# A change to a kernel

A Trainium2 kernel in raw Bass. Each change is traced through the code before it is run; then its result is given, and at the end why.

## The inputs

From the reference program:

~~~python
D_MODEL = 1024
BATCH = 1
SEQ = 1024
DEPTH = 2
GRID_W = 64
CTX_LEN = 256
HEAD_DIM = 64
ROPE_THETA = 10000.0
EPS = 1e-6
ATTN_SCALE = HEAD_DIM ** -0.5
Q_BLOCK = 128
ATT_WIDTH = D_MODEL // 2
ATT_HEADS = ATT_WIDTH // HEAD_DIM
ATT_KV_HEADS = ATT_HEADS // 4
ATT_GROUP = ATT_HEADS // ATT_KV_HEADS
ATT_KV_WIDTH = ATT_KV_HEADS * HEAD_DIM
POOL_WINDOWS = (2, 4, 8, 16)
POOL_WIDTH = D_MODEL // 4
POOL_GROUP_DIM = POOL_WIDTH // len(POOL_WINDOWS)
NA_WIDTH = D_MODEL // 4
NA_HEADS = NA_WIDTH // HEAD_DIM
NA_KH_MAX = 8
NA_KW = 16
MIX_WIDTH = ATT_WIDTH + POOL_WIDTH + NA_WIDTH
IN_SPLITS = (ATT_WIDTH, ATT_KV_WIDTH, ATT_KV_WIDTH, ATT_WIDTH,
             POOL_WIDTH, POOL_WIDTH,
             NA_WIDTH, NA_WIDTH, NA_WIDTH, NA_WIDTH)
IN_OFFSETS = tuple(int(o) for o in np.cumsum((0,) + IN_SPLITS))
IN_WIDTH = IN_OFFSETS[-1]
SPLIT_POINTS = IN_OFFSETS[1:-1]
DEPTH_2 = 1
CHUNK = 64
PLE_DIM = 256
FOX_HEADS = 8
FOX_HEAD_DIM = 64
RWKV_HEADS = 8
DECAY_LORA = 64
def setup_inputs(seed=0):
    out = dict(first_inputs(seed))
    for name, value in second_inputs(seed + 1).items():
        if name != "x":
            out[name + "_2"] = value
    return out
def setup_inputs(seed=0):
    import zlib
    import numpy as np
    out = dict(_drawn_inputs(seed))
    spreads = {}
    factors = {'att_q_gain': 8.0,
     'att_k_gain': 8.0,
     'pool_scale': 3.705,
     'na_q_gain': 8.0,
     'na_k_gain': 8.0,
     'na_rpb': 8.0,
     'k_k_2': 3.84,
     'gn_g_2': 4.255,
     'gn_b_2': 22.029,
     'g_ple_2': 200.0,
     'g_ffn_2': 3.304,
     'conv_b_2': 3.218,
     'p_2': 8.0,
     'w_ple_gate_2': 8.0,
     'w_ple_up_2': 8.0}
    for name, (base, spread) in spreads.items():
        noise = np.random.default_rng([zlib.crc32(name.encode()), seed]).standard_normal(out[name].shape)
        drawn = base * np.exp(spread * noise) if base else spread * noise
        out[name] = __import__('jax').numpy.asarray(drawn.astype(out[name].dtype))
    for name, factor in factors.items():
        out[name] = (out[name] * factor).astype(out[name].dtype)
    return out
~~~

## The kernel

This version passes the check below. Parts that the changes do not touch are left out, as marked.

~~~python
from contextlib import ExitStack
import concourse.bass as bass
import numpy as np
from concourse import mybir
ACT = mybir.ActivationFunctionType
ALU = mybir.AluOpType
AX_X = mybir.AxisListType.X
F32 = mybir.dt.float32
F32R = mybir.dt.float32r
P = 128
D = 1024
KD = D // P
# ... lines 13 to 19 left out
BANK = 512
# ... lines 21 to 28 left out
CHUNK = 64
# ... lines 30 to 32 left out
FOX_TILES = 4
C_LOW = 32
R_TILES = 4
# ... lines 36 to 40 left out
DECAY_RATE = float(np.exp(-0.5))
def constants():
# ... lines 43 to 78 left out
    heads = FOX_TILES * 2
    minus_row = np.zeros((P, heads * P), np.float32)
    for part in (0, C_LOW):
        minus_row[part:part + heads] = np.kron(-np.eye(heads), np.ones((1, P)))
# ... lines 83 to 93 left out
        self.eng, self.sem, self.n = eng, sem, 0
# ... lines 95 to 110 left out
    def sem(self, name):
        self.names += 1
        self.semaphores.append(self.nc.alloc_semaphore(f"{name}_{self.names}"))
        return self.semaphores[-1]
# ... lines 115 to 165 left out
MAIN = [(0, BANK), (BANK, BANK)]
# ... lines 167 to 169 left out
def gemm_store(pg, w_of, n, rhs, z, chunks, nk=KD, func=None):
# ... lines 171 to 193 left out
def gemm_gate(pg, w_of, n, rhs, y, y0, chunks, func=ACT.Silu):
# ... lines 195 to 227 left out
def gemm_residual(pg, w_of, n, rhs, x, parts, nk):
    nc = pg.nc
    chunks = BOTH if len(parts) == 2 else MAIN
    with ExitStack() as st:
        w = Weights(pg, st, nk)
        acc_ready, acc_free = pg.sem("acc_ready"), pg.sem("acc_free")
        with nc.Block() as block:
# ... lines 235 to 244 left out
            def _(dve):
                dve.sem_inc(acc_free, 2)
                with dve.Fori(0, n // 2) as i:
                    for b in range(2):
                        dve.wait_ge(acc_ready, 2 * i + b + 3)
                        for c0, cn, scale in parts:
                            tile = flat(x[:, bass.ds(2 * i + b, 1), c0:c0 + cn])
                            s = 1.0 if scale is None else scale(2 * i + b)
# ... lines 253 to 255 left out
def feature_norm(pg, cn, x, h, width, parts):
    nc = pg.nc
    chunks = [c for c in BOTH if c[0] < width]
    with ExitStack() as st:
# ... lines 260 to 266 left out
        with nc.Block() as block:
            @block.scalar
            def _(act):
# ... lines 270 to 275 left out
                for k in range(KD):
                    act.wait_ge(scaled, len(parts) * (k + 1))
                    for c0, cw, a, shift in parts:
                        cols = slice(c0, c0 + cw)
                        nc.scalar.activation(hi[:, k, cols], u[:, k % 2, cols], ACT.Identity,
                                             bias=0.0 if shift is None else shift(k)).then_inc(rounded, 1)
# ... lines 282 to 290 left out
            def _(dve):
                dve.wait_ge(rms_ready, 1)
                nc.vector.reciprocal(rstd[:], rstd[:]).then_inc(inv_ready, 1)
# ... lines 294 to 299 left out
                def part(k):
                    dve.wait_ge(rounded, len(parts) * (k + 1))
                    for c0, cw, a, shift in parts:
                        cols = slice(c0, c0 + cw)
                        nc.vector.scalar_tensor_tensor(lo[:, k, cols], u[:, k % 2, cols], 0.0 if shift is None else shift(k),
# ... lines 305 to 312 left out
def part_tiles(pg, tiles, dst, loads=()):
# ... lines 314 to 335 left out
def head_norm(pg, cn, jobs, width, rope):
# ... lines 337 to 339 left out
    with ExitStack() as st:
# ... lines 341 to 346 left out
        with nc.Block() as block:
# ... lines 348 to 381 left out
            def _(dve):
                step = Counter(dve, own)
                for j, (z, gain) in enumerate(jobs):
                    dve.wait_ge(rms_ready, j + 1)
                    step.done(nc.vector.reciprocal(rstd[:, j % 2], rstd[:, j % 2]))
                    nc.vector.scalar_tensor_tensor(z[:, 0:width], z[:, 0:width], gain, rstd[:, j % 2],
                                                   ALU.mult, ALU.mult).then_inc(normed, 1)
                    if rope:
                        dve.wait_ge(rot_ready, j + 1)
                        nc.vector.tensor_tensor(turned[:], flat(pg.aux[:]), cn["sin"][:], ALU.mult).then_inc(rot_used, 1)
                        step.done(nc.vector.tensor_tensor(z[:, 0:SEQ], z[:, 0:SEQ], cn["cos"][:], ALU.mult))
                        dve.wait_ge(rot_used, j + 1)
                        step.done(nc.vector.tensor_tensor(z[:, 0:SEQ], z[:, 0:SEQ], turned[:], ALU.add))
def to_token_major(pg, cn, jobs):
    nc = pg.nc
    groups = [jobs[i:i + 4] for i in range(0, len(jobs), 4)]
    turned, copied = pg.sem("turned"), pg.sem("copied")
    with nc.Block() as block:
        @block.tensor
        def _(pe):
            for g, group in enumerate(groups):
                if g >= 2:
                    pe.wait_ge(copied, sum(map(len, groups[:g - 1])))
                for j, (src, dst) in enumerate(group):
                    mm = nc.tensor.transpose(pg.aux[:, g % 2, j * P:(j + 1) * P], src, cn["ident"][:])
                mm.then_inc(turned, 1)
        @block.vector
        def _(dve):
            for g, group in enumerate(groups):
                dve.wait_ge(turned, g + 1)
                for j, (src, dst) in enumerate(group):
                    nc.vector.tensor_copy(dst, pg.aux[:, g % 2, j * P:(j + 1) * P]).then_inc(copied, 1)
def values_by_token(pg, cn, jobs):
    nc = pg.nc
    turned, rounded, parted = pg.sem("turned"), pg.sem("rounded"), pg.sem("parted")
    with nc.Block() as block:
        def bank(j):
            tiles, hi, lo = jobs[j]
            return pg.aux[:, j % 2, 0:len(tiles) * P].rearrange("p (i a n) -> p i a n", a=2, n=HD)
        @block.tensor
        def _(pe):
            for j, (tiles, hi, lo) in enumerate(jobs):
                if j >= 2:
                    pe.wait_ge(parted, j - 1)
                for i, tile in enumerate(tiles):
                    mm = nc.tensor.transpose(pg.aux[:, j % 2, i * P:(i + 1) * P], tile, cn["ident"][:])
                mm.then_inc(turned, 1)
        @block.scalar
        def _(act):
            for j, (tiles, hi, lo) in enumerate(jobs):
                act.wait_ge(turned, j + 1)
                nc.scalar.copy(hi, bank(j)).then_inc(rounded, 1)
        @block.vector
        def _(dve):
            for j, (tiles, hi, lo) in enumerate(jobs):
                dve.wait_ge(rounded, j + 1)
                nc.vector.tensor_tensor(lo, bank(j), full(hi), ALU.subtract).then_inc(parted, 1)
            dve.wait_ge(parted, len(jobs))
class Head:
    def __init__(self, q, maxima, blocks, out, sums, v_hi, v_lo, k=None, keys=None, bias=None, ones_first=False):
        self.q, self.k, self.keys, self.maxima, self.blocks, self.out, self.sums = q, k, keys, maxima, blocks, out, sums
        self.v_hi, self.v_lo, self.bias = v_hi, v_lo, bias
        self.out_rows, self.sum_rows = (slice(HD, P), slice(0, HD)) if ones_first else (slice(0, HD), slice(HD, P))
def softmax_attention(pg, cn, heads, q_cols, mask=None):
    nc = pg.nc
    n = len(heads)
    own_keys = heads[0].k is not None
    exps, first_exp, blocks, first_max = [], [0], [], [0]
    for h, head in enumerate(heads):
        for q0, qn, tiles in head.blocks:
            blocks.append((len(exps), len(exps) + len(tiles) - 1, h, q0, qn))
            for t, skip, masked in tiles:
                exps.append((h, len(blocks) - 1, t, q0, qn, skip, masked))
        first_exp.append(len(exps))
        first_max.append(first_max[-1] + len(head.maxima))
    lag = 3
    order = [("prep", 0)] + [("max", 0, i) for i in range(len(heads[0].maxima))] + [("row", 0)]
    for h in range(n):
        count, more, done = first_exp[h + 1] - first_exp[h], len(heads[h + 1].maxima) if h + 1 < n else 0, 0
        begin, end = min(4, count // 3), count - 3
# ... lines 462 to 475 stand in the diff
        return blocks[blk][2] // 2 * per_head + blk % per_head
    with ExitStack() as st:
        qs, q2 = (pg.sbuf(st, k, [P, 2, q_cols], F32R) for k in ("q_both_parts", "q_and_shift"))
        if own_keys:
            ks, k2 = (pg.sbuf(st, k, [P, 2, SEQ], F32R) for k in ("k_twice", "k_rest_and_one"))
        probs = pg.sbuf(st, "probs", [P, 2, BANK])
        p_hi, p_lo = pg.sbuf(st, "probs_hi", [P, 4, BANK], F32R), pg.sbuf(st, "probs_lo", [P, 3, BANK], F32R)
        neg_max = pg.sbuf(st, "neg_max", [P, 2, TOK // P], F32R)
        cleared, q_rounded, q_parted = pg.sem("cleared"), pg.sem("q_rounded"), pg.sem("q_parted")
        k_rounded, k_parted = pg.sem("k_rounded"), pg.sem("k_parted")
# ... lines 486 to 492 stand in the diff
        def other(h):
            return slice((h + 1) % 2 * HD, ((h + 1) % 2 + 1) * HD)
        def keys(h):
            return (ks[:, h % 2, :], k2[:, h % 2, :]) if own_keys else heads[h].keys
        def score_tile(e):
            h, blk, t, q0, qn, skip, masked = exps[e]
            return pg.acc[:, 1, e % 3 * BANK + skip:e % 3 * BANK + qn]
        with nc.Block() as block:
            @block.tensor
            def _(pe):
                def maximum(h, i):
                    q0, pieces = heads[h].maxima[i]
                    if i == 0:
                        pe.wait_ge(q_rounded, 2 * h + 1)
                        if own_keys:
                            pe.wait_ge(k_rounded, 2 * h + 2)
                        if h >= 1:
                            pe.wait_ge(row_copied, h)
                    if first_max[h] + i >= 1:
                        pe.wait_ge(max_done, first_max[h] + i)
                    col = 0
                    for c0, cw, further in pieces:
                        out = pg.acc[:, 0, col:col + cw]
                        mm = nc.tensor.matmul(out, qs[half(h), h % 2, q0:q0 + P], keys(h)[0][half(h), c0:c0 + cw],
                                              start=True, stop=not further)
                        for j, (lhs, rhs, f0) in enumerate(further):
                            mm = nc.tensor.matmul(out[:, f0:f0 + rhs.shape[-1]], lhs, rhs, start=False, stop=j == len(further) - 1)
                        col += cw
                    mm.then_inc(max_scored, 1)
                def row(h):
                    pe.wait_ge(max_done, first_max[h + 1])
                    for i, (q0, pieces) in enumerate(heads[h].maxima):
                        mm = nc.tensor.matmul(pg.acc[0:1, 0, q0:q0 + P], neg_max[:, h % 2, i:i + 1], cn["ident_r"][:],
                                              start=True, stop=True)
                    mm.then_inc(row_made, 1)
                def scores(e):
                    h, blk, t, q0, qn, skip, masked = exps[e]
                    if e == first_exp[h]:
                        pe.wait_ge(q_rounded, 2 * h + 2)
                        pe.wait_ge(q_parted, h + 1)
                        pe.wait_ge(row_copied, h + 1)
                        if own_keys:
                            pe.wait_ge(k_parted, h + 1)
                    if e >= 3:
                        pe.wait_ge(exp_done, 2 * (e - 2))
                    out, at, cols = score_tile(e), slice(t * P, (t + 1) * P), slice(q0 + skip, q0 + qn)
                    twice, rest = keys(h)
                    nc.tensor.matmul(out, twice[:, at], qs[:, h % 2, cols], start=True, stop=False)
                    mm = nc.tensor.matmul(out, rest[:, at], q2[:, h % 2, cols], start=False, stop=not masked)
                    if masked:
                        mm = nc.tensor.matmul(out[:, 0:P], cn["ident_r"][:], mask, start=False, stop=True)
                    mm.then_inc(scored, 1)
                def values(e):
                    h, blk, t, q0, qn, skip, masked = exps[e]
                    first, last, _, _, _ = blocks[blk]
                    pe.wait_ge(p_parted, e + 1)
                    if e == first and blk >= 2:
                        pe.wait_ge(out_copied, 2 * (blk - 1))
                    cols = slice(skip, qn)
                    out, ph, pl = pg.aux[:, blk % 2, cols], p_hi[:, e % 4, cols], p_lo[:, e % 3, cols]
                    head = heads[h]
                    nc.tensor.matmul(out, head.v_hi(t), ph, start=e == first, stop=False)
                    nc.tensor.matmul(out, head.v_lo(t), ph, start=False, stop=False)
                    nc.tensor.matmul(out, head.v_hi(t), pl, start=False, stop=e == last).then_inc(added, 1)
                pe.wait_ge(cleared, 1)
                for kind, j, *i in order:
                    if kind == "max":
                        maximum(j, *i)
                    elif kind == "row":
                        row(j)
                    elif kind == "exp":
                        if j < len(exps):
                            scores(j)
                        if 0 <= j - lag < len(exps):
                            values(j - lag)
            @block.scalar
            def _(act):
                def copy_out(blk):
                    first, last, h, q0, qn = blocks[blk]
                    act.wait_ge(added, last + 1)
                    if h >= 2:
                        act.wait_ge(divided, pairs_before(blk) - per_head + 1)
                    if own_keys and h % 2 == 0:
                        act.wait_ge(k_parted, h + 2)
                    nc.scalar.copy(heads[h].sums[half(h), q0:q0 + qn], pg.aux[heads[h].sum_rows, blk % 2, 0:qn]).then_inc(out_copied, 1)
                    nc.scalar.copy(heads[h].out[half(h), q0:q0 + qn], pg.aux[heads[h].out_rows, blk % 2, 0:qn]).then_inc(out_copied, 1)
                for kind, j, *i in order:
                    if kind == "exp" and j >= len(exps):
                        if j - lag - 1 in last_of:
                            copy_out(last_of[j - lag - 1])
                    elif kind == "exp":
                        h, blk, t, q0, qn, skip, masked = exps[j]
                        bias = heads[h].bias(t) if heads[h].bias else 0.0
                        act.wait_ge(scored, j + 1)
                        if j >= 4:
                            act.wait_ge(added, j - 3)
                        nc.scalar.activation(p_hi[:, j % 4, skip:qn], score_tile(j), ACT.Exp, bias=bias).then_inc(exp_done, 1)
                        if j >= 2:
                            act.wait_ge(p_parted, j - 1)
                        nc.scalar.activation(probs[:, j % 2, skip:qn], score_tile(j), ACT.Exp, bias=bias).then_inc(exp_done, 1)
                        if j - lag - 1 in last_of:
                            copy_out(last_of[j - lag - 1])
            @block.vector
            def _(dve):
                step = Counter(dve, own)
                def prep(h):
                    if h >= 2:
                        dve.wait_ge(scored, first_exp[h - 1])
                    head, b, cols = heads[h], h % 2, slice(0, heads[h].q.shape[-1])
                    nc.vector.tensor_copy(qs[half(h), b, cols], head.q).then_inc(q_rounded, 1)
                    if own_keys:
                        for rows in (half(h), other(h)):
                            nc.vector.tensor_copy(ks[rows, b, :], head.k).then_inc(k_rounded, 1)
                    nc.vector.tensor_copy(q2[0:HD, b, cols], head.q).then_inc(q_rounded, 1)
                    dve.wait_ge(q_rounded, 2 * h + 1)
                    nc.vector.tensor_tensor(qs[other(h), b, cols], head.q, full(qs[half(h), b, cols]), ALU.subtract).then_inc(q_parted, 1)
                    if own_keys:
                        dve.wait_ge(k_rounded, 2 * h + 1)
                        nc.vector.tensor_tensor(k2[0:HD, b, :], head.k, full(ks[half(h), b, :]), ALU.subtract).then_inc(k_parted, 1)
                def copy_row(h):
                    dve.wait_ge(row_made, h + 1)
                    cols = slice(0, heads[h].q.shape[-1])
                    nc.vector.tensor_copy(q2[HD:HD + 1, h % 2, cols], pg.acc[0:1, 0, cols]).then_inc(row_copied, 1)
                def maximum(h, i):
                    if i == 0 and h >= 2:
                        dve.wait_ge(row_made, h - 1)
                    width = sum(cw for c0, cw, further in heads[h].maxima[i][1])
# ... lines 620 to 630 stand in the diff
                    step.done(nc.vector.memset(full(k2[HD:HD + 1]), 1.0))
                dve.sem_inc(cleared, 1)
                for kind, j, *i in order:
                    if kind == "prep":
                        prep(j)
                    elif kind == "max":
                        maximum(j, *i)
# ... lines 638 to 646 stand in the diff
                    h, blk, t, q0, qn, skip, masked = exps[e]
                    cols = slice(skip, qn)
                    pool.wait_ge(exp_done, 2 * e + 2)
                    if e >= 3:
                        pool.wait_ge(added, e - 2)
                    nc.gpsimd.tensor_tensor(p_lo[:, e % 3, cols], probs[:, e % 2, cols], full(p_hi[:, e % 4, cols]),
# ... lines 653 to 666 stand in the diff
def part_keys(pg, k, twice, rest):
    nc = pg.nc
    n = k.shape[0] // HD
    rounded, parted, cleared = pg.sem("rounded"), pg.sem("parted"), pg.sem("cleared")
    with nc.Block() as block:
        @block.scalar
        def _(act):
            for i in range(n):
                for half in range(2):
                    nc.scalar.copy(twice[half * HD:(half + 1) * HD, i, :], k[i * HD:(i + 1) * HD]).then_inc(rounded, 1)
            act.wait_ge(rounded, 2 * n)
        @block.vector
        def _(dve):
            nc.vector.memset(full(rest[HD:P]), 0.0).then_inc(cleared, 1)
            dve.wait_ge(cleared, 1)
            nc.vector.memset(full(rest[HD:HD + 1]), 1.0).then_inc(cleared, 1)
            for i in range(n):
                dve.wait_ge(rounded, 2 * i + 2)
                nc.vector.tensor_tensor(rest[0:HD, i, :], k[i * HD:(i + 1) * HD], full(twice[i * HD:(i + 1) * HD, i, :]),
                                        ALU.subtract).then_inc(parted, 1)
            dve.wait_ge(parted, n)
            dve.wait_ge(cleared, 2)
def set_middles(pg, v_hi, v_lo):
    done = pg.sem("middles_set")
    with pg.nc.Block() as block:
        @block.vector
        def _(dve):
            for v, value in ((v_hi, 1.0), (v_lo, 0.0)):
                middle = v.rearrange("p t (i a n) -> p t i a n", a=3, n=HD)[:, :, :, 1, :]
                pg.nc.vector.memset(full(middle), value).then_inc(done, 1)
            dve.wait_ge(done, 2)
def beside_middle(v, t, head):
    c0 = head // 2 * 3 * HD + head % 2 * HD
    return v[:, t, c0:c0 + 2 * HD]
def around_middle(v):
    return v.rearrange("p t (i a n) -> p t i a n", a=3, n=HD)[:, :, :, 0::2, :]
def attention(pg, cn, units, groups, cols, tiles, span):
    nc = pg.nc
    n = len(units)
    group_of, slot_of, first_turn = {}, {}, [0]
    for g, (u0, count, dst) in enumerate(groups):
        for u in range(u0, u0 + count):
            group_of[u], slot_of[u] = g, u - u0
    for u in range(n):
        first_turn.append(first_turn[-1] + (len(units[u][3]) + 3) // 4)
    with ExitStack() as st:
        probs = pg.sbuf(st, "probs", [P, 2, cols])
        probs_t = pg.sbuf(st, "probs_t", [P, 2, tiles, span * P])
        neg_max = pg.sbuf(st, "neg_max", [P, 2])
        sums = pg.sbuf(st, "sums", [P, 2])
        inv_sums = pg.sbuf(st, "inv_sums", [P, 2])
        turn, value = pg.aux[:, 0, :], pg.aux[:, 1, :]
        scores_ready, max_ready, exp_done = pg.sem("scores_ready"), pg.sem("max_ready"), pg.sem("exp_done")
        inv_ready, probs_ready = pg.sem("inv_ready"), pg.sem("probs_ready")
        turned, turn_copied = pg.sem("turned"), pg.sem("turn_copied")
        out_ready, out_copied, own = pg.sem("out_ready"), pg.sem("out_copied"), pg.sem("dve_step")
        with nc.Block() as block:
            @block.tensor
            def _(pe):
                def score_piece(u, i):
                    pieces = units[u][0]
                    c0, cw, products = pieces[i]
                    if i == 0 and u >= 2:
                        pe.wait_ge(exp_done, u - 1)
                    for j, (lhs, rhs) in enumerate(products):
                        mm = nc.tensor.matmul(pg.acc[:, u % 2, c0:c0 + cw], lhs, rhs, start=(j == 0),
                                              stop=(j == len(products) - 1))
                    if i == len(pieces) - 1:
                        mm.then_inc(scores_ready, 1)
                def turn_group(v, i):
                    if i == 0:
                        pe.wait_ge(probs_ready, v + 1)
                    t = first_turn[v] + i
                    if t >= 1:
                        pe.wait_ge(turn_copied, t)
                    for j in range(4 * i, min(4 * i + 4, len(units[v][3]))):
                        mm = nc.tensor.transpose(turn[:, (j % 4) * P:(j % 4 + 1) * P],
                                                 probs[:, v % 2, j * P:(j + 1) * P], cn["ident"][:])
                    mm.then_inc(turned, 1)
                def values(g):
# ... lines 747 to 749 left out
                    if g >= 1:
                        pe.wait_ge(out_copied, g)
# ... lines 752 to 769 left out
            def _(dve):
# ... lines 771 to 779 left out
                def invert(u):
                    dve.wait_ge(exp_done, u + 1)
                    nc.vector.reciprocal(inv_sums[:, u % 2:u % 2 + 1], sums[:, u % 2:u % 2 + 1]).then_inc(inv_ready, 1)
# ... lines 783 to 790 left out
                for u in range(n + 2):
# ... lines 792 to 794 left out
                    if 0 <= u - 1 < n:
                        invert(u - 1)
# ... lines 797 to 802 left out
            def _(act):
                for u in range(n + 2):
                    v = u - 2
                    if u < n:
# ... lines 807 to 810 left out
                        nc.scalar.activation(probs[:, u % 2, 0:width], pg.acc[:, u % 2, 0:width], ACT.Exp,
                                             bias=neg_max[:, u % 2:u % 2 + 1],
                                             accum_out=sums[:, u % 2:u % 2 + 1]).then_inc(exp_done, 1)
                    if v >= 0 and slot_of[v] == groups[group_of[v]][1] - 1:
                        g = group_of[v]
                        act.wait_ge(out_ready, g + 1)
                        nc.scalar.copy(groups[g][2], value[0:HD, 0:groups[g][1] * P]).then_inc(out_copied, 1)
# ... lines 818 to 825 left out
    nc, I = pg.nc, pg.ins
# ... lines 827 to 879 left out
    nc, I = pg.nc, pg.ins
# ... lines 881 to 944 left out
    nc, I = pg.nc, pg.ins
# ... lines 946 to 997 left out
    nc, I = pg.nc, pg.ins
# ... lines 999 to 1028 left out
def mixers(pg, cn, l, feats, st):
    nc, I = pg.nc, pg.ins
# ... lines 1031 to 1035 left out
    with ExitStack() as att:
# ... lines 1037 to 1055 left out
        def query_head(h):
            lo, kv = h % 2 * HD, h // 4
            maxima = [(qb * P, [(c0, cw, []) for c0, cw in BOTH]) for qb in range(SEQ // P)]
            blocks = [(q0, BANK, [(t, 0, False) for t in range(n_tiles)]) for q0, _ in MAIN]
            if q_ctx:
                maxima += [(SEQ + qb * P, [(SEQ, CTX, [])]) for qb in range(q_ctx)]
                blocks.append((SEQ, CTX, [(t, 0, False) for t in range(SEQ // P, n_tiles)]))
            return Head(z[lo:lo + HD, h // 2, 0:SEQ + q_ctx * P], maxima, blocks, att_mix[:, h // 2, :],
# ... lines 1064 to 1066 left out
        softmax_attention(pg, cn, [query_head(h) for h in range(8)], SEQ + q_ctx * P)
# ... lines 1068 to 1118 left out
def add_tiles(pg, dst, src):
    added = pg.sem("added")
    with pg.nc.Block() as block:
        @block.vector
        def _(dve):
            n = dst.shape[1]
            for k in range(n):
                pg.nc.vector.tensor_tensor(dst[:, k, :], dst[:, k, :], src[:, k, :], ALU.add).then_inc(added, 1)
            dve.wait_ge(added, n)
# ... lines 1128 to 1253 left out
    nc, I = pg.nc, pg.ins
# ... lines 1255 to 1310 left out
def forgetting_attention(pg, cn, h, yT):
    nc, I = pg.nc, pg.ins
    n_heads, n_tiles = FOX_TILES * 2, SEQ // P
    with ExitStack() as st:
# ... lines 1315 to 1340 left out
        def forgetting_head(i):
# ... lines 1342 to 1352 left out
            blocks = [(q0, BANK, [(t, max(0, t * P - q0), t * P >= q0) for t in range((q0 + BANK) // P)]) for q0, _ in MAIN]
            return Head(q[lo:lo + HD, i // 2, :], maxima, blocks, yT[:, i // 2, :], k[:, i // 2, :], lambda t: beside_middle(v_hi, t, i),
                        lambda t: beside_middle(v_lo, t, i), k=k[lo:lo + HD, i // 2, :],
                        bias=lambda t: minus_c[:, t, i:i + 1], ones_first=i % 2 == 1)
        softmax_attention(pg, cn, [forgetting_head(i) for i in range(n_heads)], SEQ, mask=causal[:, 1, :])
# ... lines 1358 to 1365 left out
def rwkv_prepare(pg, cn, z, cols, a_in, b_in, bonus, end_decay):
    nc, I = pg.nc, pg.ins
    with ExitStack() as st:
        lora = pg.sbuf(st, "lora", [P, R_TILES * P])
        running = pg.sbuf(st, "running", [P, SEQ])
        sig, total, before, inv, cur, prev, rate, kk, sq = (
            pg.sbuf(st, k, [P, SEQ]) for k in ("sig", "total", "before", "inv_decay", "decay", "prev_decay", "rate", "kk", "sq"))
# ... lines 1373 to 1377 left out
        with nc.Block() as block:
# ... lines 1379 to 1427 left out
            def _(dve):
# ... lines 1429 to 1431 left out
                for p in range(R_TILES):
# ... lines 1433 to 1447 left out
                    step.done(nc.vector.reciprocal(sq[:], sq[:]))
# ... lines 1449 to 1459 left out
def rwkv_scan(pg, cn, z, a_in, b_in, end_decay):
    nc, I = pg.nc, pg.ins
# ... lines 1462 to 1470 left out
    order = [(0, s, None) for s in inner_steps]
    for t in range(n_tiles):
        if t + 1 < n_tiles:
            done = 0
            for i, s in enumerate(inner_steps):
                order.append((t + 1, s, None))
                while done < len(outer_steps) and (done + 1) * Q <= (i + 1) * len(outer_steps):
                    order.append((t, None, outer_steps[done]))
                    done += 1
        else:
            order += [(t, None, s) for s in outer_steps]
    with ExitStack() as st:
# ... lines 1483 to 1510 left out
        with nc.Block() as block:
# ... lines 1512 to 1517 left out
            def _(pe):
                def inner(t, s):
                    q = t * Q + at[s]
                    dst, heads = region[q % 2], by_head[q % 2]
                    if q >= 2:
                        pe.wait_ge(used, q - 1)
                    if s in (AB, AK, RB, RK):
                        lhs, rhs = {AB: (b_of, a_of), AK: (k_of, a_of), RB: (b_of, r_of), RK: (k_of, r_of)}[s]
                        for h in range(H):
                            mm = nc.tensor.matmul(heads[:, slot(h)], lhs(h, t), rhs(h, t), start=True, stop=True)
# ... lines 1528 to 1535 left out
                    elif s == FIRST:
                        pe.wait_ge(level_ready, t * LEVELS + 1)
                        for h in range(H):
                            mm = nc.tensor.matmul(heads[:, h], level_t[:, t * LEVELS % 2, h, :], cn["ident"][:], start=True, stop=True)
                    else:
# ... lines 1541 to 1550 left out
                        for h in range(H):
# ... lines 1552 to 1554 left out
                            mm = nc.tensor.matmul(heads[:, h], lhs, rhs, start=True, stop=True)
# ... lines 1556 to 1604 left out
                for t, s_in, s_out in order:
                    if s_in is not None:
# ... lines 1607 to 1610 left out
            def _(dve):
# ... lines 1612 to 1616 left out
                def inner(t, s):
                    q, b = t * Q + at[s], t % 2
                    src, heads = region[q % 2], by_head[q % 2]
                    dve.wait_ge(made, q + 1)
                    if s == AB:
                        op = tt(ab_t[:], heads, across(masks["strict"][:]), ALU.mult)
                    elif s in (AK, RB, RK):
# ... lines 1624 to 1626 left out
                        op = tt(dst[:, b], heads, across(masks[m][:]), ALU.mult)
# ... lines 1628 to 1631 left out
                    elif s == FIRST:
                        op = tt(inv[:], heads, across(cn["ident"][:]), ALU.add)
                    elif s[0] == "g":
                        op = nc.vector.tensor_copy(g_sb[:], heads)
                    elif s[0] == "t":
                        op = tt(inv[:], inv[:], heads, ALU.add)
                    else:
                        op = tt(inv_t[:, b], inv_t[:, b], heads, ALU.add)
                    op.then_inc(used, 1)
                def outer(t, ci, s):
                    n = 2 * t + ci
                    if s == 3:
# ... lines 1644 to 1646 left out
                        sums = ps_s.rearrange("p (a n) -> p a n", a=R_TILES)
                        step.done(tt(state[0:HD, :, 0:HD], state[0:HD, :, 0:HD], sums[0:HD, :, 0:HD], ALU.add))
                        step.done(tt(state[HD:P, :, HD:P], state[HD:P, :, HD:P], sums[HD:P, :, HD:P], ALU.add))
                        tt(state[:], state[:], end_decay[:, :, n:n + 1].to_broadcast([P, R_TILES, P]), ALU.mult).then_inc(state_ready, 1)
                for t, s_in, s_out in order:
                    if s_in is not None:
# ... lines 1653 to 1656 left out
            def _(act):
                for t, s_in, s_out in order:
                    if s_out is None:
# ... lines 1660 to 1668 left out
                    elif s == 3:
                        act.wait_ge(y_ready, n + 1)
                        tokens = slice(n * CHUNK, (n + 1) * CHUNK)
                        heads = ps_y.rearrange("p (a b n) -> p a b n", b=2, n=CHUNK)
                        for odd in range(2):
                            nc.scalar.copy(a_in[odd * HD:(odd + 1) * HD, :, tokens], heads[:, :, odd, :]).then_inc(y_copied, 1)
# ... lines 1675 to 1693 left out
def rwkv_finish(pg, cn, z, cols, y, bonus):
    nc, I = pg.nc, pg.ins
    with ExitStack() as st:
# ... lines 1697 to 1702 left out
        with nc.Block() as block:
# ... lines 1704 to 1736 left out
            def _(dve):
# ... lines 1738 to 1740 left out
                for p in range(R_TILES):
# ... lines 1742 to 1745 left out
                    step.done(nc.vector.reciprocal(rstd[:], rstd[:]))
# ... lines 1747 to 1752 left out
    nc, I = pg.nc, pg.ins
# ... lines 1754 to 1825 left out
    nc, I = pg.nc, pg.ins
# ... lines 1827 to 1892 left out
        pg = Program(nc, ins, out, stack)
        cn = {k: pg.sbuf(stack, k, [P, P]) for k in ("ident", "head_mean", "rot", "mean")}
        cn["eps"] = pg.sbuf(stack, "eps", [P, 1])
        pg.ones = pg.sbuf(stack, "ones", [P, 1])
# ... lines 1897 to 1970 left out
~~~

## The check

Each version is built for the chip and then run in the instruction-level simulator with its race detector on. The run must end, and the outputs must be finite and agree with the reference within bounds. A version can fail by a data race, a semaphore race, a deadlock, NaN or inf, wrong values, a read of memory that it has not written, or a refusal by the build. The simulator fills memory that was never written with NaN and refuses most reads of bytes that still belong to an earlier tile. The race detector takes semaphore waits and drains, with what follows from them, as order. Queue order serves between TensorE's matmuls and transposes, except in the row-tile case below; on another engine it does not order a compute instruction's write after an earlier compute instruction's read, whatever the distance. It also counts as data races, when nothing orders them, two engines on one PSUM bank and 32-partition quadrant, reads included; two matmuls from different row tiles of one tiling mode into one bank and quadrant; and two Pool instructions in which different Q7 cores both read or both write the same 16 partitions, the cores being counted from each operand's start partition. A wait on an engine's compute instruction covers its earlier compute instructions. Most reads of SBUF or PSUM bytes last written under another tensor's name are refused, padding included.

## Change 1, to the kernel above

~~~diff
--- before.py
+++ after.py
@@ -462,14 +462,14 @@
         for i in range(count):
             order.append(("exp", first_exp[h] + i))
             if h + 1 < n:
-                if i == begin - 1:
+                if i == 0:
                     order.append(("prep", h + 1))
                 while done < more and i >= begin and done * (end - begin) < (i - begin + 1) * more:
                     order.append(("max", h + 1, done))
                     done += 1
                 if i == end:
                     order.append(("row", h + 1))
-    order += [("exp", len(exps) + i) for i in range(lag + 5)]
+    order += [("exp", len(exps) + i) for i in range(lag + 8)]
     last_of = {last: blk for blk, (first, last, h, q0, qn) in enumerate(blocks)}
     per_head = len(blocks) // n
     def pairs_before(blk):
@@ -486,7 +486,7 @@
         max_scored, max_done = pg.sem("max_scored"), pg.sem("max_done")
         row_made, row_copied = pg.sem("row_made"), pg.sem("row_copied")
         scored, exp_done, p_parted = pg.sem("scored"), pg.sem("exp_done"), pg.sem("p_parted")
-        added, out_copied, inverted = pg.sem("added"), pg.sem("out_copied"), pg.sem("inverted")
+        added, out_copied, inverted = pg.sem("added"), pg.sem("out_copied"), [pg.sem("inverted") for _ in range(2)]
         divided, own = pg.sem("divided"), pg.sem("dve_step")
         def half(h):
             return slice(h % 2 * HD, (h % 2 + 1) * HD)
@@ -620,11 +620,11 @@
                     dve.wait_ge(max_scored, first_max[h] + i + 1)
                     nc.vector.tensor_reduce(neg_max[:, h % 2, i:i + 1], pg.acc[:, 0, 0:width], AX_X, ALU.max,
                                             negate=True).then_inc(max_done, 1)
-                def invert(blk):
+                def invert(blk, piece):
                     first, last, h, q0, qn = blocks[blk]
                     dve.wait_ge(out_copied, 2 * blk + 2)
-                    sums = heads[h].sums[:, q0:q0 + qn]
-                    nc.vector.reciprocal(sums, sums).then_inc(inverted, 1)
+                    sums = heads[h].sums[:, q0 + piece * qn // 4:q0 + (piece + 1) * qn // 4]
+                    nc.vector.reciprocal(sums, sums).then_inc(inverted[pairs_before(blk) % 2], 1)
                 step.done(nc.vector.memset(full(q2[HD:P]), 0.0))
                 if own_keys:
                     step.done(nc.vector.memset(full(k2[HD:P]), 0.0))
@@ -638,9 +638,10 @@
                     elif kind == "row":
                         copy_row(j)
                     elif kind == "exp":
-                        blk = last_of.get(j - lag - 2)
-                        if blk is not None and blocks[blk][2] % 2 == 1:
-                            invert(blk)
+                        for piece in range(4):
+                            blk = last_of.get(j - lag - 2 - piece)
+                            if blk is not None and blocks[blk][2] % 2 == 1:
+                                invert(blk, piece)
             @block.gpsimd
             def _(pool):
                 def part(e):
@@ -653,14 +654,14 @@
                                             ALU.subtract).then_inc(p_parted, 1)
                 def divide(blk):
                     first, last, h, q0, qn = blocks[blk]
-                    pool.wait_ge(inverted, pairs_before(blk) + 1)
+                    pool.wait_ge(inverted[pairs_before(blk) % 2], 4 * (pairs_before(blk) // 2 + 1))
                     out = heads[h].out[:, q0:q0 + qn]
                     nc.gpsimd.tensor_tensor(out, out, heads[h].sums[:, q0:q0 + qn], ALU.mult).then_inc(divided, 1)
                 for kind, j, *i in order:
                     if kind == "exp":
                         if j < len(exps):
                             part(j)
-                        blk = last_of.get(j - lag - 4)
+                        blk = last_of.get(j - lag - 7)
                         if blk is not None and blocks[blk][2] % 2 == 1:
                             divide(blk)
                 pool.wait_ge(divided, len(blocks) // 2)
~~~

### Trace

1. The hunks, in order.
 - Order list: `("prep", h + 1)` moves from `i == begin - 1` to `i == 0`. It touches qs, q2, ks, k2 and the semaphores q_rounded, q_parted, k_rounded, k_parted.
 - The tail grows from `lag + 5` to `lag + 8` entries.
 - `inverted` becomes a list of two semaphores.
 - `invert(blk, piece)` takes a quarter of the columns of `sums` and increments `inverted[pairs_before(blk) % 2]`.
 - The Vector exp step runs up to four pieces, at offsets `j - lag - 2 - piece`.
 - `divide` waits on its parity semaphore for `4 * (pairs_before(blk) // 2 + 1)`, and moves from `j - lag - 4` to `j - lag - 7`.

2. Counts. In forgetting_attention, block 0 has 4 tiles and block 1 has 8, so count = 12, begin = min(4, 4) = 4, end = 9, per_head = 2. Prep moves from i = 3 to i = 0. In the mixers `n_tiles` and `q_ctx` are set in lines left out. With ten tiles and context queries, for instance, a head has 10 + 10 + 2 = 22 entries and per_head = 3.

3. Does the earlier prep overwrite operands that matmuls still read? prep(h+1) runs `if h >= 2: dve.wait_ge(scored, first_exp[h - 1])`, which with its own index is scored >= first_exp[h]. The slot (h+1)%2 was last used by head h-1, whose scores have indices up to first_exp[h]-1. For prep(2) in forgetting attention, that is scored >= first_exp[1] = 12, all of head 0. Maxima of head 0 come earlier on TensorE, and a wait on an engine's compute instruction covers its earlier compute instructions. prep(1) uses slot 1 for the first time. The wait itself protects the slot, not the old list position.

4. Write after read on the Vector queue: prep(h-1) reads `full(qs[half(h), b, cols])` in its subtract, and prep(h+1) writes those bytes. Queue order does not serve there. The subtract increments q_parted, scores of h-1 wait for q_parted, and prep(h+1) waits for those scores. The ks read follows the same path through k_parted. Both are ordered. q2 row HD is written by copy_row later in the queue, after the same scored wait, so that row is free too.

5. Can prep at i = 0 deadlock? It needs scores(first_exp[h]-1), which waits exp_done from ScalarE position first_exp[h]-4. In the other direction, ScalarE `copy_out` of an even head waits `k_parted, h + 2`, met by prep(h+1). The first such copy stands at last + 4 = first_exp[h] + 3 + 4 = first_exp[h] + 7, behind everything that prep needs. With prep at first_exp[h] there is no cycle. TensorE's first maximum(h+1) comes at i = 4, after prep in list order.

6. Does prep still read intact q and k? Forgetting heads give `k[:, i // 2, :]` as sums. An even head copies sums into its own half after k_parted >= h+2, so both heads of the pair have been read. An odd head writes its own half after its scores, which wait for its own k_parted. Moving the read earlier brings it no closer to these writes. The mixers' sums argument lies in left-out lines; an earlier read of q cannot be overtaken by a later copy that was formerly after it.

7. Pieces: `q0 + piece * qn // 4` evaluates as (piece*qn)//4. For qn = 512 the edges are 0, 128, 256, 384, 512; for 256 they are 0, 64, 128, 192, 256. The union is exact and disjoint. Each piece waits `out_copied, 2 * blk + 2`, all copies through the odd head's block; ScalarE issues them in block order, so the even head's copy of those columns is covered. Each of the four in-place reciprocals reads only bytes of its own piece.

8. List end: with lag = 3, pieces fall at last+5, +6, +7, +8 and divide at last+10. The final last is len-1, giving len+7 for the last piece and len+9 for divide. The new tail reaches len+10. TensorE guards `j < len(exps)` and `0 <= j - lag < len(exps)`, ScalarE takes the copy-only branch, and Pool guards part. The final `divided` wait of len(blocks)//2 is reached.

9. Can a piece from another block satisfy a divide? In the 22-entry example the odd head's lasts relative to its start are 9, 19, 21. Pieces of 19 fall at 24 to 27, pieces of 21 at 26 to 29: the two interleave on the Vector queue. Their pair indices are 1 and 2, so they count on semaphores 1 and 0. Index 1 waits inverted[1] >= 4; index 2 waits inverted[0] >= 8, of which the first four came from index 0, with last = 9 and pieces at 14 to 17. The next same-parity index after 1 is 3, one head pair later. Thus each threshold is met only by all four pieces of its block. With per_head = 2, lasts 3 and 11 give pieces 8 to 11 and 16 to 19, no overlap. One engine in order increments each semaphore, so no two increments compete.

10. Does the later divide block anyone? ScalarE copy_out for h >= 2 waits `divided, pairs_before(blk) - per_head + 1`, the same block of the previous pair. For an even head that copy sits at last(h-1,b) + count + 4, at least +16 in the count of 12; the divide sits at +10 and its last piece at +8. Pool position +10 follows part entries that need ScalarE only up to +10, below +16. The Vector position +8 may follow maxima that TensorE issues after scores there; those need ScalarE at +5 and values needing Pool at +5. Every dependence points to an earlier list position or, within the same one, toward TensorE, so it unwinds. For the first block of forgetting head 2: last(1,0) = 15, pieces 20 to 23, divide 25, copy 31.

11. Interleaving pieces with maxima: for block 1 of odd head h-1, pieces now fall at first_exp[h]+4 to +7, among maxima of h+1. They touch SBUF sums, while the reduces touch acc bank 0 and neg_max; bytes are disjoint. Does a Pool divide of one block overlap a Vector piece of another? Columns differ by q0. Sums reuse by a later pair goes through divided, which follows inverted, so ScalarE's rewrite is ordered after both the reciprocals and the multiply.

12. Operands: Vector reciprocal on SBUF slices and the same Pool multiply; no PSUM operand for Pool. The two Pool operands start at partition 0, so each Q7 core stays on its own 16 partitions, as the Trainium skill's GPSIMD page assigns them. One more semaphore per call; its release is in left-out lines, and nothing printed shows a shortage.

13. Weighing: no fault followed from any place. The riskiest new access is the Pool multiply reading a block's four reciprocal pieces while another block's pieces interleave. It is closed by `pool.wait_ge(inverted[pairs_before(blk) % 2], 4 * (pairs_before(blk) // 2 + 1))`. The earlier prep is closed by its scored wait. The forecast is that the version passes.

Verdict before the run: it passes the check (chance of passing: 91 in 100).

### Result

The version passed the check.

## Why change 1 passed

A near version failed with a data race:

~~~text
RaceCondition: Single-core race (core 0)
READ(z_47) without proper synchronization with prior op WRITE(z_47) which is DVE instruction #157, but this READ is only synchronized with DVE instructions through #155.
Prior Instruction I-3717 : DVE Reciprocal wait:S[out_copied_98]>=10 out=[dt.float32@z_47_set+7296:[[7680, 128], [1, 128]]] in=[dt.float32@z_47_set+7296:[[7680, 128], [1, 128]]]  update:S[inverted_99]++1
Current Instruction I-4084 :  PL TensorTensor wait:S[inverted_99]>=8 out=[dt.float32@att_mix_42_set+512:[[5120, 128], [1, 512]]] in=[dt.float32@att_mix_42_set+512:[[5120, 128], [1, 512]], dt.float32@z_47_set+6912:[[7680, 128], [1, 512]]] op=AluOpType.mult  update:S[divided_100]++1
~~~

From that version to this one:

~~~diff
--- before.py
+++ after.py
@@ -487,5 +487,5 @@
         row_made, row_copied = pg.sem("row_made"), pg.sem("row_copied")
         scored, exp_done, p_parted = pg.sem("scored"), pg.sem("exp_done"), pg.sem("p_parted")
-        added, out_copied, inverted = pg.sem("added"), pg.sem("out_copied"), pg.sem("inverted")
+        added, out_copied, inverted = pg.sem("added"), pg.sem("out_copied"), [pg.sem("inverted") for _ in range(2)]
         divided, own = pg.sem("divided"), pg.sem("dve_step")
         def half(h):
@@ -625,5 +625,5 @@
                     dve.wait_ge(out_copied, 2 * blk + 2)
                     sums = heads[h].sums[:, q0 + piece * qn // 4:q0 + (piece + 1) * qn // 4]
-                    nc.vector.reciprocal(sums, sums).then_inc(inverted, 1)
+                    nc.vector.reciprocal(sums, sums).then_inc(inverted[pairs_before(blk) % 2], 1)
                 step.done(nc.vector.memset(full(q2[HD:P]), 0.0))
                 if own_keys:
@@ -655,5 +655,5 @@
                 def divide(blk):
                     first, last, h, q0, qn = blocks[blk]
-                    pool.wait_ge(inverted, 4 * pairs_before(blk) + 4)
+                    pool.wait_ge(inverted[pairs_before(blk) % 2], 4 * (pairs_before(blk) // 2 + 1))
                     out = heads[h].out[:, q0:q0 + qn]
                     nc.gpsimd.tensor_tensor(out, out, heads[h].sums[:, q0:q0 + qn], ALU.mult).then_inc(divided, 1)
~~~

The riskiest place is the Pool multiply, which reads four reciprocal pieces while the next block's pieces run on the Vector queue. The near version's message pins it. The Reciprocal waits `out_copied` >= 10, so it is block 4, and its offset 7296 = 6912 + 384 makes it piece 3. The multiply waits `inverted` >= 8, pair index 1, over the 512 columns from 6912.

Ten tiles plus a two-tile context block fit this: counted from the odd head's start, block lasts 9, 19 and 21 put pieces at 14 to 17, 24 to 27 and 26 to 29. At entry 26 the loop issues block 5's piece 0 before block 4's piece 2. On one semaphore the increments read: four from block 3, two from block 4, then block 5, block 4 (8th), block 5, block 4's piece 3 (10th). The 8th is block 4's piece 2, so a wait for 8 leaves piece 3, #157, uncovered. Between the two stand the first reduce for head 3, which the order list puts after entry 26, and block 5's piece 1. Counted one by one, #155 is that reduce, which Pool reaches through `max_done`, TensorE's scores and `exp_done`.

`then_inc(inverted[pairs_before(blk) % 2], 1)` separates the two neighbours. Index 1 waits for 4 on semaphore 1; index 2 waits for 8 on semaphore 0, whose first four came from index 0. The rule, from code and message: a shared count orders a reader after a write only if no foreign increment can take its place.

On a chip. No chip run of this version is shown, and a pass in the simulator leaves that open.

The trace in hindsight. Step 9 decided it: the interleaving 24 to 27 against 26 to 29, with thresholds 4 and 8; recounted, they hold, and the near version's message confirms the hazard. Step 11 is false in "the reduces touch acc bank 0": they read `pg.acc[:, 0, 0:width]`, and `copy_row` reads `heads[h].q.shape[-1]` fp32 columns of index 0: 1024 in forgetting attention, two banks of 512, and 1280 in the mixers with two context tiles. Its conclusion stands, since sums lie in SBUF. Step 6 left the mixers' sums open because the line is left out; the message shows them in z_47. Step 2's 22 entries were only an example; the message's block 4 with pair index 1 calls for three blocks per head and fits them. Step 12 left the semaphore total open; the pass settles it for the build.

To carry over. When a change splits a signalled operation into pieces spread over a schedule, list the increments of neighbouring blocks in issue order and check that no threshold on a shared semaphore can be reached before the last of the reader's own pieces.
